# A change to a kernel

A Trainium2 kernel in raw Bass. Each change is traced through the code before it is run; then its result is given, and at the end why.

## The inputs

From the reference program:

~~~python
D_MODEL = 1024
BATCH = 1
SEQ = 256
DEPTH = 1
DEC_BATCH = 1
DEC_SEQ = 1024
PAST_LEN = 256
GRID_W = 64
N_HEADS = 8
HEAD_DIM = 64
V_DIM = 2 * HEAD_DIM
ATTN_WIDTH = N_HEADS * V_DIM
D_HYENA = D_MODEL // 2
HYENA_ORDER = 2
FILTER_EMB = 33
FILTER_HIDDEN = 64
D_FF = 4 * D_MODEL
ROPE_THETA = 10000.0
EPS = 1e-6
Q_BLOCK = 128
DECAY_TARGET = 1e-2
FAST_DECAY_PCT = 0.3
SLOW_DECAY_PCT = 1.5
Q_COLS = N_HEADS * 2 * HEAD_DIM
K_COLS = N_HEADS * 2 * HEAD_DIM
V_COLS = N_HEADS * V_DIM
HY_COLS = 3 * D_HYENA
GATE_COLS = 2 * D_MODEL
IN_COLS = Q_COLS + K_COLS + V_COLS + HY_COLS + GATE_COLS
SPLITS = (Q_COLS, Q_COLS + K_COLS, Q_COLS + K_COLS + V_COLS, Q_COLS + K_COLS + V_COLS + HY_COLS)
kernel_name = "diff_hyena_prefix_dit_step"
~~~

The reference program's inputs, by name, type and shape:

~~~text
x_prompt: float32 [1, 256, 1024]
x_sample: float32 [1, 1024, 1024]
cache_k: float32 [1, 1, 256, 8, 2, 64]
cache_v: float32 [1, 1, 256, 8, 128]
c: float32 [1, 1024]
c_ctx: float32 [1024]
w_ada: float32 [1, 1024, 6144]
b_ada: float32 [1, 6144]
norm1_g: float32 [1, 1024]
norm2_g: float32 [1, 1024]
w_in: float32 [1, 1024, 6656]
lam_q1: float32 [1, 64]
lam_k1: float32 [1, 64]
lam_q2: float32 [1, 64]
lam_k2: float32 [1, 64]
attn_subln_g: float32 [1, 128]
conv_w: float32 [1, 3, 1536]
conv_b: float32 [1, 1536]
filt_w1: float32 [1, 33, 64]
filt_b1: float32 [1, 64]
filt_w2: float32 [1, 64, 64]
filt_b2: float32 [1, 64]
filt_w3: float32 [1, 64, 2048]
filt_freq: float32 [1, 64]
hy_bias: float32 [1, 2, 512]
w_br_attn: float32 [1, 1024, 1024]
w_br_hy: float32 [1, 512, 1024]
w_out: float32 [1, 1024, 1024]
w_up: float32 [1, 1024, 4096]
w_down: float32 [1, 4096, 1024]
final_g: float32 [1024]
~~~

## The kernel

This version passes the check below. Parts that the changes do not touch are left out, as marked.

~~~python
from contextlib import ExitStack, contextmanager
import math
import numpy as np
import concourse.bass as bass
from concourse import mybir
F32 = mybir.dt.float32
F32R = mybir.dt.float32r
ALU = mybir.AluOpType
ACT = mybir.ActivationFunctionType
AX = mybir.AxisListType
P = 128
D = 1024
KD = D // P
CTX, LAT, PAST = 256, 1024, 256
T = CTX + LAT
TT = T // P
SEGS = [(0, CTX), (CTX, LAT)]
CHUNKS = [(0, 256), (256, 512), (768, 512)]
NC = len(CHUNKS)
BANKS = 2 * NC
HEADS, HD, VD = 8, 64, 128
CH = 512
CHT = CH // P
FF = 4 * D
# ... lines 25 to 27 left out
Q_U, K_U, U_U, G_U = 8, 8, 12, 16
# ... lines 29 to 42 left out
    def over(self, name, offset, shape, dt=F32):
        return self.nc.alloc_sbuf_tensor_at(f"{self.name}_{name}", shape, dt, offset=offset)
    def sem(self, name):
        self.sems.append(self.nc.alloc_semaphore(name=f"{self.name}_{name}"))
        return self.sems[-1]
# ... lines 48 to 59 left out
def products(pe, out, w_hi, w_lo, x_hi, x_lo, first, last, loose=False):
# ... lines 61 to 64 left out
    at, m = CHUNKS[c]
# ... lines 66 to 76 left out
def stage_heads(nc, g, h_hi, h_lo, ahead_at, ahead_hi, ahead_lo):
    WITH_ADA = ADA_U - FIRST_ADA
    ADA_AT = [2] * 2 + [1] * (N_QK - 2)
# ... lines 80 to 86 left out
        st.clears = True
        first_at = st.place()
# ... lines 89 to 130 left out
            def load(j):
                if j >= AHEAD + 2:
                    sp.wait_ge(lo_done, j - 1 - AHEAD)
                src = g.d["w_proj"][j // 2 + j % 2 * Q_U] if j < N_QK else g.d["w_v"][j - N_QK]
                sp.dma_start(raw[j % 2][:], src).then_inc(raw_in[j % 2], 16)
# ... lines 136 to 198 left out
            def weights(j):
                act.wait_ge(raw_in[j % 2], 16 * ((j - AHEAD) // 2 + 1))
                if QUARTERS <= j < N_QK + QUARTERS:
                    act.wait_ge(out_mm, NC * (j - QUARTERS + 1))
                elif j == N_QK + NB * QUARTERS - 1:
                    act.wait_ge(out_mm, QK_O + TT)
                elif j >= N_QK + QUARTERS:
                    act.wait_ge(quarter, j - N_QK - QUARTERS + 1)
                act.activation(w_hi[j % QUARTERS][:], raw[j % 2][:], ACT.Copy).then_inc(hi_done, 1)
# ... lines 208 to 239 left out
            def weights(j):
                pool.wait_ge(hi_done, j + 1 - AHEAD)
                pool.tensor_tensor(w_lo[j % QUARTERS][:], raw[j % 2][:], w_hi[j % QUARTERS][:], ALU.subtract
                                   ).then_inc(lo_done, 1)
# ... lines 244 to 353 left out
def stage_attention(nc, g, h_hi, h_lo, w_hi, w_lo, l0_all, ss_all):
    N = U_U + G_U
    OUTS = N * NC
# ... lines 357 to 368 left out
        first_at = st.place()
# ... lines 370 to 376 left out
        st.sb("first", [P, 4 * KD * P])
# ... lines 378 to 404 left out
            def load(j):
                if j >= AHEAD + 2:
                    sp.wait_ge(lo_done, j - 1 - AHEAD)
                sp.dma_start(raw[j % 2][:], g.d["w_proj"][N_QK + j]).then_inc(raw_in[j % 2], 16)
# ... lines 409 to 458 left out
            def weights(j):
                pool.wait_ge(hi_done, j + 1 - AHEAD)
                pool.tensor_tensor(w_lo[j % 2][:], raw[j % 2][:], w_hi[j % 2][:], ALU.subtract).then_inc(lo_done, 1)
# ... lines 462 to 546 left out
            def weights(j):
                act.wait_ge(raw_in[j % 2], 16 * ((j - AHEAD) // 2 + 1))
                if j >= 2:
                    act.wait_ge(out_mm, NC * (j - 1))
                act.activation(w_hi[j % 2][:], raw[j % 2][:], ACT.Copy).then_inc(hi_done, 1)
# ... lines 552 to 678 left out
LAT_FT, CTX_FT = LAT // P, CTX // P
FTILES = LAT_FT + CTX_FT
HALF_T = [LAT // 2 // P, CTX // 2 // P]
# ... lines 682 to 717 left out
def stage_head(nc, g, h_hi, h_lo, h_at):
# ... lines 719 to 722 left out
    RUN_AT = [x for x, (_, part) in enumerate(RUNS_OF) if part != "even"] + [R]
    EVENS = [sum(part == "even" for _, part in RUNS_OF[:x]) for x in range(R + 1)]
    POOL_LOWS = [1, 3, 5]
    N = CTX + LAT
# ... lines 727 to 736 left out
    OB = 5
    ROWS_FROM = ODD_UNITS - 1
    with stage(nc, "fd") as st:
        x_at = st.place()
        x_hi, x_lo = (st.sb(f"x{n}", [P, NL, CH], F32R) for n in ("hi", "lo"))
        xc_hi, xc_lo = (st.sb(f"xc{n}", [P, NX, CH], F32R) for n in ("hi", "lo"))
# ... lines 743 to 745 left out
        acc = st.sb("acc", [P, T])
        w_ada = [st.over("wada0", acc_at, [P, ADA_K, ADA_N]), st.sb("wada1", [P, ADA_K, ADA_N])]
        row_buf = st.over("adarow", acc_at + 4 * ADA_K * ADA_N, [P, ADA_N])
        row, half = 4 * T, 4 * CH
        at = h_at
# ... lines 751 to 771 left out
        at = x_at + 4 * NL * CH
# ... lines 773 to 797 left out
        (squared, token_sums, var_done, std_done, rstd_done, spread, r_done, xa_done, shifted, h_h, h_l) = (
            st.sem(x) for x in ("squared", "token_sums", "var_done", "std_done", "rstd_done", "spread", "r_done", "xa_done",
                                "shifted", "h_h", "h_l"))
# ... lines 801 to 804 left out
        row_in = [st.sem(f"row_in{k}") for k in range(KD)]
        tab_in = [st.sem(f"tab_in{s}") for s in range(TAB_SLOTS)]
        stored = [st.sem(f"stored{s}") for s in range(OB)]
# ... lines 808 to 1177 left out
            def square(k):
                act.wait_ge(*x_landed(k))
                act.activation(stream[k % STREAM][:], stream[k % STREAM][:], ACT.Square).then_inc(squared, 1)
# ... lines 1181 to 1477 left out
    first, L, tile = (CTX, LAT, tile) if tile < HALF_T[0] else (0, CTX, tile - HALF_T[0])
# ... lines 1479 to 1483 left out
    first, L, tile = (CTX, LAT, tile) if tile < HALF_T[0] else (0, CTX, tile - HALF_T[0])
    last = first + L - 1 - tile * P
# ... lines 1486 to 1502 left out
FWD_PAIR = [[0, 1, 2, 3, 0, 1, 2, 3, 0, 1], [1, 3, 2, 0, 1, 3, 2, 0, 1, 2]]
TOGETHER = 2
def stage_hyena(nc, g, z, v_at):
    JOBS = [(mirror, tile) for tile in range(HT) for mirror in range(2)]
    LAT_JOBS = 2 * HALF_T[0]
    with stage(nc, "hy") as st:
        early_at = st.place()
        e_hi, e_lo, o_hi, o_lo = (st.sb(x, [P, HT, CH], F32R) for x in ("ehi", "elo", "ohi", "olo"))
        x2 = st.over("x2", early_at, [P, CHT, T])
# ... lines 1512 to 1521 left out
        x1 = [st.over(f"x1{c}", spec_at + c * 4 * T, [P, T]) for c in range(2)] + [
            st.sb(f"x1{c}", [P, T]) for c in range(2, CHT)]
# ... lines 1524 to 1567 left out
        def _(pe):
# ... lines 1569 to 1614 left out
            for o in range(2):
# ... lines 1616 to 1634 left out
                for i in range(HT):
                    n = o * HT + i
                    if i < 2:
                        pair = 2 + n % 2
                        last = max(x for x in range(FTILES) if FWD_PAIR[o][x] == pair)
# ... lines 1640 to 1642 left out
                    for x, (q, half) in enumerate(PARTS):
                        hi, lo = (gs_hi, gs_lo) if half else (gc_hi, gc_lo)
# ... lines 1645 to 1816 left out
GATE1, SHIFT2, SCALE2, GATE2 = (n * KD for n in (2, 3, 4, 5))
SEG_OF = [0, 1, 1]
def stage_merge(nc, g, z, z_at, l0_all, ss_all, early_at, x2, o_first):
    K = HEADS + CHT
    N = HEADS * UNITS
    JOBS = [(m, tile) for tile in range(HT) for m in range(2)]
# ... lines 1823 to 1829 left out
    with stage(nc, "mg") as st:
        st.clears = True
        x2_at, first_at = early_at, early_at + 4 * CHT * T
        assert st.place() == early_at
        st.sb("early", [P, CHT * T + ON_Z * UNITS * VD])
# ... lines 1835 to 1861 left out
        hi_done, lo_done, sig, mm, gated, summed = (
            st.sem(x) for x in ("hi_done", "lo_done", "sig", "mm", "gated", "summed"))
# ... lines 1864 to 1869 left out
        def block_columns(n):
            cols = folded_columns(*JOBS[n])
# ... lines 1872 to 1903 left out
        def _(act):
            def weights(n):
                s = n % 2
                act.wait_ge(raw_in[s], 16 * (n // 2 + 1))
                if n >= 2:
                    act.wait_ge(mm, NC * (n - 1))
                act.activation(w_hi[s][:], raw[s][:], ACT.Copy).then_inc(hi_done, 1)
# ... lines 1911 to 1954 left out
        def _(pool):
            def weights(n):
                pool.wait_ge(hi_done, n + 1)
                pool.tensor_tensor(w_lo[n % 2][:], raw[n % 2][:], w_hi[n % 2][:], ALU.subtract).then_inc(lo_done, 1)
# ... lines 1959 to 1978 left out
        def _(pe):
# ... lines 1980 to 1994 left out
            def part(n, k, c):
# ... lines 1996 to 2032 left out
        def _(dve):
# ... lines 2034 to 2044 left out
            def lower(h):
                for i, (r, n) in enumerate(GROUP_OF):
                    q = h * G + i
                    cols = slice(r * P, (r + n) * P)
# ... lines 2049 to 2075 left out
            for n in range(KD):
                dve.wait_ge(sig, n + 1)
                for c, (at, m) in enumerate(CHUNKS):
                    dve.wait_ge(mm, n * NC + c + 1)
                    for h in range(2):
                        part = gate[n % 2][:, h, at:at + m]
                        a = dve.tensor_tensor(part, part, bank[h][c][:, 0:m], ALU.mult)
# ... lines 2083 to 2090 stand in the diff
OUT_BANKS = 5
GEMM_BANKS = 4
W_SLOTS = 4
GT = 4
GROUPS = FF // P // GT
PAIRS_UP = FF // P // 2
# ... lines 2097 to 2104 stand in the diff
    first = [(0, i, 0) for i in (5, 6, 3, 7, 4)]
# ... lines 2106 to 2114 stand in the diff
        last = i == GROUPS - 1
        if last:
            jobs += [(GT * i + n // 2, n, c) for c in C_ORDER for n in range(KD)]
        else:
            jobs += [(GT * i + n // 2, n, c) for n in range(KD) for c in range(NC)]
    return jobs
# ... lines 2121 to 2127 stand in the diff
    FIRST_LAST = len(DOWNS) - NC * KD
    UP_AT = {job: x for x, job in enumerate(UPS)}
    COPIED = {job: n + 1 for n, job in enumerate(x for x in EMPTIED if x[1] in (1, 5, 6))}
    RECTIFIED = {job: n + 1 for n, job in enumerate(x for x in EMPTIED if x[1] == 4)}
# ... lines 2132 to 2138 stand in the diff
        row = 4 * T
        g3_at, small_at, x_at = base + 8 * row, base + 8 * row + 4096, base + 9 * row
        first_at, second_at = x_at + KD * row, x_at + 2 * KD * row
        w_at = second_at + KD * row
        slot = 8 * KD * P
        assert rows_to == x_at and next_at == w_at + slot + 3 * slot // 2
        st.sb("space", [P, (w_at + 5 * slot - base) // 4])
# ... lines 2146 to 2152 stand in the diff
            return [st.over(f"{name}{x}", at + i * 4 * HK * w, [P, HK, w], dt)[:]
                    for i, x, dt in ((0, "hi", F32R), (1, "lo", F32R), (1, "whole", F32))]
        f = {}
        t_at = base
        for p, (c, d) in enumerate(PARTS_OF):
# ... lines 2158 to 2160 left out
            f["b22", p], f["t1", p] = (factor(f"{n}{p}", block_at[d] + i * size, w) for i, n in enumerate(("b22", "t1")))
            f["t2", p], f["t3", p] = (factor(f"{n}{p}", t_at + i * size, w) for i, n in enumerate(("t2", "t3")))
# ... lines 2163 to 2171 stand in the diff
        w_hi, w_lo = ([st.over(f"w{x}{s}", slot_at[s] + i * 4 * KD * P, [P, KD, P], F32R) for s in range(W_SLOTS)]
                      for i, x in enumerate(("hi", "lo")))
# ... lines 2174 to 2178 left out
        g_hi.append(st.over("ghi3", g3_at, [P, 1, HK, P], F32R))
        g_lo.append(st.over("glo3", g3_at + 4 * HK * P, [P, 1, HK, P], F32R))
# ... lines 2181 to 2189 stand in the diff
        bank = [st.bank(f"b{i}") for i in range(8)]
        up_bank = {1: bank[0:2], 6: bank[0:2], 7: bank[0:2], 4: bank[0:2], 2: bank[2:4], 5: bank[4:6], 3: bank[4:6]}
        down_bank = bank[2:6]
# ... lines 2193 to 2196 left out
        raw_in = [st.sem(f"raw_in{s}") for s in range(2)]
        x_in, hi_done, lo_done, m_h, m_l, mm, added, sq_done, summed, sums, var_done, std_done, rstd_done, diag_done = (
            st.sem(x) for x in ("x_in", "hi_done", "lo_done", "m_h", "m_l", "mm", "added", "sq_done", "summed", "sums",
# ... lines 2200 to 2212 stand in the diff
        def quad(c):
            at, m = QUADS[c]
            return slice(at, at + m)
        def columns(c):
            at, m = CHUNKS[c]
            return slice(at, at + m)
# ... lines 2219 to 2232 left out
        def up_cols(job):
            _, i, p = job
            return quad(PARTS_OF[p][i in (3, 7)])
# ... lines 2236 to 2252 stand in the diff
                if 3 <= j <= N_OUT + 1:
                    sp.wait_ge(lo_done, j - 2)
                elif N_OUT + 1 < j <= N_OUT + 2 * PAIRS_UP + 1:
                    q = (j - N_OUT) // 2 - 1
                    sp.wait_ge(sums_made, 4 * q + 4)
                    sp.wait_ge(gl_done, 4 * q + (4 if j % 2 else 1))
                elif j > N_OUT + 2 * PAIRS_UP + 1:
                    sp.wait_ge(lo_done, j - 2 - 2 * PAIRS_UP)
                sp.dma_start(raw[j % 2][:], g.d["w_tail"][source(j)]).then_inc(raw_in[j % 2], 16)
            def keep(n, cols, sem):
                sp.dma_start(g.x1[n, :, cols], x1[:, n, cols]).then_inc(sem, 16)
            def store_u(job):
# ... lines 2265 to 2269 left out
                cols = quad(p)
# ... lines 2271 to 2273 left out
            def load_u(group):
                s = group % 2
                if group >= 2:
                    sp.wait_ge(u_l, 2 * group - 2)
                    sp.wait_ge(u_l2, 2 * group - 2)
                for k in range(GT):
# ... lines 2280 to 2308 stand in the diff
                    load(N_OUT + 2 * q + 2)
                elif (i, p) == (5, 0 if q else 1):
                    load(N_OUT + 2 * q + 3)
                if job == (PAIRS_UP - 1, 5, 0):
                    sp.wait_ge(up_mm, UP_AT[PAIRS_UP - 1, 2, 1] + 1)
# ... lines 2314 to 2324 stand in the diff
            for j in range(3, N_DOWN):
                load(first + j)
                if j % GT == 3 and j // GT + 2 < GROUPS:
                    load_u(j // GT + 2)
# ... lines 2329 to 2335 stand in the diff
            def out_weights(j):
                if j >= N_OUT:
                    return
                act.wait_ge(*landed(j))
                if j == 2:
                    act.wait_ge(mm, LAST_OUT[0] + 1)
# ... lines 2342 to 2350 left out
            def down_weights(j):
                if j >= N_DOWN:
                    return
                act.wait_ge(*landed(N_OUT + 2 * PAIRS_UP + j))
                if j == 0:
                    act.wait_ge(gl_done, 4 * PAIRS_UP - 1)
                elif j < W_SLOTS:
                    act.wait_ge(up_mm, UP_AT[PAIRS_UP - 1, (2, 6, 7)[j - 1], 1] + 1)
                else:
                    act.wait_ge(down_mm, LAST_DOWN[j - W_SLOTS] + 1)
                act.activation(w_hi[j % W_SLOTS][:], raw[j % 2][:], ACT.Copy).then_inc(hi_done, 1)
# ... lines 2362 to 2380 stand in the diff
            def square(q):
                n, cols = sum_cols(q)
                act.wait_ge(added, adds_before_sum(q))
                if q == 0:
                    act.wait_ge(mm, LAST_OUT[1] + 1)
                if q >= 2:
                    act.wait_ge(summed, q - 1)
                act.activation(sq[q % 2][:, 0:cols.stop - cols.start], x1[:, n, cols], ACT.Square).then_inc(sq_done, 1)
            def deviation(q, at):
                norm = int(q >= NQ)
                act.wait_ge(var_done, q + 1)
                act.activation(std[:, norm, at], var[:, norm, at], ACT.Sqrt).then_inc(std_done, 1)
            def shift(c, k):
                act.wait_ge(xm_done, c * KD + k + 1)
                act.activation(x1[:, k, quad(c)], x1[:, k, quad(c)], ACT.Identity,
                               bias=g.mod[:, SHIFT2 + k, QUAD_SEG[c]:QUAD_SEG[c] + 1]).then_inc(shifted, 1)
# ... lines 2397 to 2401 left out
            def late_upper(name, p):
                d = PARTS_OF[p][1]
                hi, _, src = f[name, p]
                if name == "b22":
                    act.wait_ge(shifted, (d + 1) * KD)
                    src = x1[:, HK:KD, quad(d)]
                else:
                    act.wait_ge(t_made, 4 * p + ("t1", "t2", "t3", "t4").index(name) + 1)
                if name == "t4":
                    act.wait_ge(low["b22"], p + 1)
                act.activation(hi, src, ACT.Copy).then_inc(late_h, 1)
            def empty(job):
# ... lines 2414 to 2433 left out
                act.activation(tmp[:, int(i == 5), quad(p)], src, ACT.Copy).then_inc(copied, 1)
            def prepare(job):
# ... lines 2436 to 2438 left out
                elif (i, p) == (6, 1):
                    up_weights(q + 1, 1)
# ... lines 2441 to 2454 stand in the diff
                if y >= 2:
                    act.wait_ge(summed, SQ1 + y - 1)
# ... lines 2457 to 2463 stand in the diff
                if k == 2:
                    out_weights(1)
            for i, k in enumerate(M_LATE):
                for c in (2, 3):
                    act.activation(m_hi[c][:, k], m_row[k][:, quad(c)], ACT.Copy).then_inc(m_h, 1)
                if i in (1, 3):
                    out_weights(2 + i // 2)
            for n in range(KD):
                out_weights(n + W_SLOTS)
                square(n)
# ... lines 2474 to 2532 stand in the diff
                if LAST_DOWN[j] == x:
                    down_weights(j + W_SLOTS)
# ... lines 2535 to 2544 left out
        def _(pool):
            def weights(j):
                if j >= N_OUT + N_DOWN:
                    return
                pool.wait_ge(hi_done, j)
                hi, lo = weight_slot(j)
                s = j % 2
                pool.tensor_tensor(lo[:], raw[s][:], hi[:], ALU.subtract).then_inc(lo_done, 1)
            def up_weights(q, i):
# ... lines 2554 to 2558 left out
                elif i == 3:
                    src = raw[1][:, HK:].rearrange("p (h k) c -> p h k c", h=1)
# ... lines 2561 to 2571 stand in the diff
                    src = x1[:, HK:KD, quad(PARTS_OF[p][1])]
                elif name == "t1":
                    pool.wait_ge(t_made, 4 * p + 2)
                pool.wait_ge(late_h, 5 * p + at)
                pool.tensor_tensor(lo, src, hi, ALU.subtract).then_inc(low[name], 1)
            def lower_u(group):
                s = group % 2
                if group == 0:
                    pool.wait_ge(up_mm, UP_AT[PAIRS_UP - 1, 3, 1] + 1)
                elif group == 1:
                    for p in range(2):
                        for r in range(2):
                            pool.wait_ge(u_stored[r][p], 16 * PAIRS_UP)
                else:
                    pool.wait_ge(down_mm, LAST_DOWN[GT * (group - 1) - 1] + 1)
# ... lines 2587 to 2603 stand in the diff
            up_weights(0, 2)
            up_weights(0, 3)
# ... lines 2606 to 2625 left out
        def _(pe):
# ... lines 2627 to 2629 left out
            def out_part(x, k):
                j, n, c = OUTS[x]
                hi, lo = weight_slot(j)
                return products(pe, bank[x % OUT_BANKS][:, 0:QUADS[c][1]], hi[:, k], lo[:, k], m_hi[c][:, k],
                                m_lo[c][:, k], k == 0, k == KD - 1)
            def token_sums(norm, q, after, at):
                pe.wait_ge(summed, after)
                if q in (2, 3):
                    pe.wait_ge(var_done, q)
                total, dst = (facc, p_sum) if norm else (acc, norm_sum)
                for t in range(TT)[at]:
                    ins = pe.matmul(dst[:, t:t + 1], total[:, t * P:(t + 1) * P], g.ones[:, 0:1], start=True, stop=True)
                ins.then_inc(sums, 1)
            def spread_out(norm, q, at):
                pe.wait_ge(diag_done, q + 1)
                dst, src = (p_r[C_ORDER[q - NQ]], fdiag) if norm else (norm_bank[q], diag)
                m = (at.stop - at.start) * P
                pe.matmul(dst[:, 0:m], g.ones[:], src[:, at, :], start=True, stop=True).then_inc(spread, 1)
            def quad_tiles(c):
                return slice(QUADS[c][0] // P, (QUADS[c][0] + QUADS[c][1]) // P)
            def up(job):
# ... lines 2651 to 2676 left out
                hi, lo, _ = f[FACTOR[i], p]
# ... lines 2678 to 2686 left out
            def down(x):
# ... lines 2688 to 2690 left out
                group = j // GT
# ... lines 2692 to 2709 left out
            for x in range(2, len(OUTS)):
                j, n, c = OUTS[x]
                pe.wait_ge(lo_done, j)
                if x == 2 * KD:
                    pe.wait_ge(m_l, 4 * KD)
# ... lines 2715 to 2724 stand in the diff
                    token_sums(0, 1, SQ0, quad_tiles(1))
# ... lines 2726 to 2731 stand in the diff
                    token_sums(0, 3, SQ1, quad_tiles(3))
                elif job == (0, 2, 0):
# ... lines 2734 to 2745 left out
        def _(dve):
            def out_add(x):
                _, n, c = OUTS[x]
                dve.wait_ge(mm, x + 1)
                s = QUAD_SEG[c]
                dve.scalar_tensor_tensor(out=x1[:, n, quad(c)], in0=bank[x % OUT_BANKS][:, 0:QUADS[c][1]],
                                         scalar=g.mod[:, GATE1 + n, s:s + 1], in1=x1[:, n, quad(c)],
                                         op0=ALU.mult, op1=ALU.add).then_inc(added, 1)
            def sum_up(q):
# ... lines 2755 to 2761 stand in the diff
                    dve.tensor_tensor(acc[:, cols], acc[:, cols], src, ALU.add).then_inc(summed, 1)
            def scale_of(q, at):
# ... lines 2764 to 2772 left out
                ins.then_inc(diag_done, 1)
            def modulate(c, k):
# ... lines 2775 to 2783 stand in the diff
                c, d = PARTS_OF[p]
                top, bottom = x1[:, 0:HK], x1[:, HK:KD]
                t1, t2 = f["t1", p][2], f["t2", p][2]
                if name == "t1":
                    dve.wait_ge(shifted, d * KD + HK)
                    ins = dve.tensor_tensor(t1, top[:, :, quad(d)], top[:, :, quad(c)], ALU.subtract)
                elif name == "t3":
                    ins = dve.tensor_tensor(f["t3", p][2], bottom[:, :, quad(d)], top[:, :, quad(d)], ALU.subtract)
# ... lines 2792 to 2795 left out
                else:
                    dve.wait_ge(t_made, 4 * p + 2)
# ... lines 2798 to 2803 stand in the diff
                dve.tensor_tensor(lo, src, hi, ALU.subtract).then_inc(low[name], 1)
            def weight_sums(q):
                if q >= PAIRS_UP:
                    return
                for s in range(2):
                    dve.wait_ge(*landed(N_OUT + 2 * q + s))
# ... lines 2810 to 2822 left out
            def empty(job):
# ... lines 2824 to 2829 left out
                dve.wait_ge(up_mm, UP_AT[job] + 1)
                dve.wait_ge(copied, COPIED[q, {2: 1, 3: 6, 7: 5}[i], p])
                if q and i in (2, 7):
                    dve.wait_ge(u_stored[r][p], 16 * q)
                dve.tensor_tensor(out, up_bank[i][p][:, 0:w], tmp[:, r, quad(p)], ALU.add).then_inc(mixed, 1)
# ... lines 2835 to 2841 stand in the diff
                elif group == 1:
                    for p in range(2):
                        for r in range(2):
# ... lines 2845 to 2851 stand in the diff
                _, n, c = DOWNS[x]
                s, m = SEG_OF[c], CHUNKS[c][1]
                dve.wait_ge(down_mm, x + 1)
                if x < NC * KD:
# ... lines 2856 to 2863 stand in the diff
                if first:
                    dve.tensor_copy(facc[:, cols], fsq[:, y % 2, cols]).then_inc(summed, 1)
                else:
                    dve.wait_ge(summed, SQ1 + y)
                    dve.tensor_tensor(facc[:, cols], facc[:, cols], fsq[:, y % 2, cols], ALU.add).then_inc(summed, 1)
            def finish(b, k):
                c = C_ORDER[b]
# ... lines 2871 to 2877 stand in the diff
            for s in range(2):
# ... lines 2879 to 2898 left out
            sum_up(KD - 1)
# ... lines 2900 to 2946 stand in the diff
            late_lower("t2", 1, 3)
# ... lines 2948 to 2950 left out
            for job in EMPTIED[9:]:
# ... lines 2952 to 2959 stand in the diff
                    if x % (NC * KD) == 2 and j // GT + 1 < GROUPS:
# ... lines 2961 to 2978 left out
def build(nc, d, scratch="Internal"):
# ... lines 2980 to 2992 left out
    g.u, g.x1 = dram("s_u", (FF // P, P, T)), dram("s_x1", (KD, P, T))
    g.y, g.new_k, g.new_v = d["y"], d["new_k"], d["new_v"]
    with stage(nc, "all") as st:
# ... lines 2996 to 2999 left out
        g.n1, g.n2, g.fg = (st.sb(n, [P, KD]) for n in ("n1", "n2", "fg"))
        g.mod = st.sb("mod", [P, ADA_U, 2])
        g.subln, g.neg_lam = st.sb("subln", [P, 1]), st.sb("neglam", [P, 1])
        l0_all, ss_all = (st.sb(n, [P, HEADS * UNITS]) for n in ("l0", "ss"))
        with stage(nc, "h") as hs:
            h_at = hs.place()
            h_hi = hs.sb("hi", [P, KD, T], F32R)
            h_lo = hs.sb("lo", [P, KD, T], F32R)
            ahead = stage_head(nc, g, h_hi, h_lo, h_at)
            first = stage_heads(nc, g, h_hi, h_lo, *ahead)
            v_at = stage_attention(nc, g, h_hi, h_lo, *first, l0_all, ss_all)
        with stage(nc, "z") as zs:
            z_at = zs.place()
            z = [zs.sb(n, [P, HT, CH]) for n in ("F", "M")]
            early = stage_hyena(nc, g, z, v_at)
# ... lines 3015 to 3055 left out
def two_parts(a):
    a = np.ascontiguousarray(a, dtype=np.float32)
    hi = rounded(a)
# ... lines 3059 to 3129 left out
        "fg": tiles_T(i["final_g"]),
# ... lines 3131 to 3171 left out
~~~

## The check

Each version is built for the chip and then run in the instruction-level simulator with its race detector on. The run must end, and the outputs must be finite and agree with the reference within bounds. A version can fail by a data race, a semaphore race, a deadlock, NaN or inf, wrong values, a read of memory that it has not written, or a refusal by the build. The simulator fills memory that was never written with NaN and refuses most reads of bytes that still belong to an earlier tile.

## Change 1, to the kernel above

~~~diff
--- before.py
+++ after.py
@@ -2083,8 +2083,8 @@
                     a.then_inc(gated, 1)
     return m_row, first_at + 4 * T, next_at, next_raw, next_hi, next_lo
 C_ORDER = (1, 2, 0)
-QUADS = [(0, 256), (256, 384), (640, 256), (896, 384)]
-QUAD_SEG = [0, 1, 1, 1]
+QUADS = [(256, 384), (0, 256), (896, 384), (640, 256)]
+QUAD_SEG = [1, 0, 1, 1]
 NQ = len(QUADS)
 MID = T // 2
 PARTS_OF = [(0, 2), (1, 3)]
@@ -2097,8 +2097,8 @@
 HK = KD // 2
 def out_jobs():
     jobs = [(n, n, c) for n in range(KD) for c in (0, 1)]
-    jobs += [(KD + n, n, c) for n in range(KD - 2) for c in (2, 3)]
-    jobs += [(KD + n, n, c) for c in (2, 3) for n in (KD - 2, KD - 1)]
+    jobs += [(KD + n, n, 2) for n in range(KD)]
+    jobs += [(2 * KD + n, n, 3) for n in range(KD)]
     return jobs
 def up_products():
     begun = [(0, i, g) for i in (1, 2) for g in range(2)]
@@ -2106,9 +2106,10 @@
     early = [(1, 1, 0), (1, 2, 0)]
     second = [(0, i, 1) for i in (5, 6, 3, 7, 4)]
     rest = [(q, i, g) for q in range(1, PAIRS_UP) for i in (1, 2, 5, 6, 3, 7, 4) for g in range(2)]
-    order = begun + first + early + second + [x for x in rest if x not in early]
+    rest = [x for x in rest if x not in early]
+    last = [(PAIRS_UP - 1, i, g) for i in (1, 2, 5, 3, 6, 7, 4) for g in range(2)]
     parts = [(0, i, 0) for i in (1, 2, 5, 6, 3, 7, 4)] + early + [(0, i, 1) for i in (1, 2, 5, 6, 3, 7, 4)]
-    return order, parts + order[len(parts):]
+    return begun + first + early + second + rest[:-len(last)] + last, parts + rest
 def down_jobs():
     jobs = []
     for i in range(GROUPS):
@@ -2121,7 +2122,7 @@
 def stage_tail(nc, g, from_at, m_row, rows_to, next_at, next_raw, next_hi, next_lo):
     OUTS, DOWNS = out_jobs(), down_jobs()
     UPS, EMPTIED = up_products()
-    N_OUT = 2 * KD
+    N_OUT = 3 * KD
     N_DOWN = GT * GROUPS
     LAST_OUT = {j: x for x, (j, _, _) in enumerate(OUTS)}
     LAST_DOWN = {j: x for x, (j, _, _) in enumerate(DOWNS)}
@@ -2132,7 +2133,7 @@
     MIXED = {job: n + 1 for n, job in enumerate(x for x in EMPTIED if x[1] in (2, 3, 7))}
     GROUP_AT = {1: (0, 0), 2: (0, 1), 5: (1, 0), 6: (1, 1), 3: (2, 0), 7: (2, 1), 4: (3, 0)}
     M_LATE = [4, 5, 0, 1, 2, 3, 6, 7]
-    SQ0, SQ1 = KD, KD + KD - 2 + 4
+    SQ0, SQ1 = KD, 3 * KD
     with stage(nc, "tl") as st:
         base = st.place()
         assert base == from_at
@@ -2146,7 +2147,7 @@
         a = st.sb("a", [P, KD, 2])
         x1 = st.over("x1", x_at, [P, KD, T])
         xr = st.over("xr", x_at, [P, KD, T], F32R)
-        block_at = [first_at, first_at + KD * 8 * 256, second_at, second_at + KD * 8 * 256]
+        block_at = [first_at, first_at + KD * 8 * QUADS[0][1], second_at, second_at + KD * 8 * QUADS[2][1]]
         m_hi, m_lo = ([st.over(f"m{x}{c}", block_at[c] + i * 4 * KD * QUADS[c][1], [P, KD, QUADS[c][1]], F32R)
                        for c in range(NQ)] for i, x in enumerate(("hi", "lo")))
         def factor(name, at, w):
@@ -2163,9 +2164,11 @@
             t_at += 2 * size
             f["t4", p] = [x[:, HK:KD, QUADS[q][0]:QUADS[q][0] + w] for x, q in ((xr, d), (xr, c), (x1, c))]
         FACTOR = {1: "b11", 2: "b21", 5: "t1", 6: "t2", 3: "b22", 7: "t3", 4: "t4"}
-        sq = [st.over(f"sq{s}", base + 28672 + s * 4 * MID, [P, MID]) for s in range(2)]
-        acc = st.over("acc", base + 33792, [P, T])
-        diag = st.over("diag", base + 16384, [P, TT, P])
+        late_at = base + 2 * 8 * HK * QUADS[0][1]
+        diag = st.over("diag", late_at, [P, TT, P])
+        sq = [st.over(f"sq{s}", late_at + row + s * 4 * MID, [P, MID]) for s in range(2)]
+        acc = st.over("acc", late_at + 2 * row, [P, T])
+        assert late_at + 3 * row <= base + 8 * row
         var, std, rstd = (st.over(x, small_at + i * 96, [P, 2, TT]) for i, x in enumerate(("var", "std", "rstd")))
         raw = [st.over(f"raw{s}", w_at + s * 4 * KD * P, [P, KD, P]) for s in range(2)]
         slot_at = [w_at + slot * (1 + s) for s in range(W_SLOTS)]
@@ -2181,9 +2184,10 @@
         tmp = x1[:, 0:2]
         u_out = x1[:, 2:4]
         u_raw, u_hi, u_lo = ([st.over(f"{n}{s}", at[s], [P, GT, T], dt) for s in range(2)] for n, at, dt in (
-            ("ur", (first_at, second_at + GT * row), F32), ("uhi", (first_at + GT * row, x_at + GT * row), F32R),
+            ("ur", (first_at, base + GT * row), F32), ("uhi", (first_at + GT * row, x_at + GT * row), F32R),
             ("ulo", (second_at, x_at), F32R)))
-        x2 = st.over("x2", base, [P, KD, T])
+        x2 = [st.over(f"x2{k}", second_at + (HK + k) * row if k < HK else base + (k - HK) * row, [P, T])
+              for k in range(KD)]
         fsq = st.over("fsq", first_at, [P, 2, T])
         facc = st.over("facc", first_at + 2 * row, [P, T])
         fdiag = st.over("fdiag", first_at + 3 * row, [P, TT, P])
@@ -2200,13 +2204,13 @@
                                 "var_done", "std_done", "rstd_done", "diag_done"))
         spread, xm_done, shifted, first_h, first_l, t_made, late_h, a_done = (st.sem(x) for x in (
             "spread", "xm_done", "shifted", "first_h", "first_l", "t_made", "late_h", "a_done"))
-        half_out, quad_out = ([st.sem(f"{n}{s}") for s in range(2)] for n in ("half_out", "quad_out"))
+        x1_out = [st.sem(f"x1_out{s}") for s in range(3)]
         low = {n: st.sem(f"low_{n}") for n in ("b22", "t1", "t2", "t3", "t4")}
         gh_done, gl_done, sums_made, up_mm, copied, rectified, mixed, made, squared = (st.sem(x) for x in (
             "gh_done", "gl_done", "sums_made", "up_mm", "copied", "rectified", "mixed", "made", "squared"))
         u_stored = [[st.sem(f"u_stored{r}{p}") for p in range(2)] for r in range(2)]
         row_in = [st.sem(f"row_in{k}") for k in range(KD)]
-        u_in = [st.sem(f"u_in{s}") for s in range(2)]
+        u_in = [[st.sem(f"u_in{s}{k}") for k in range(GT)] for s in range(2)]
         u_h, u_l, u_l2, down_mm, f_added, scaled, stored = (
             st.sem(x) for x in ("u_h", "u_l", "u_l2", "down_mm", "f_added", "scaled", "stored"))
         block = st.block()
@@ -2236,17 +2240,11 @@
         def sum_cols(q):
             if q < SQ0:
                 return q, slice(0, MID)
-            q -= SQ0
-            if q < KD - 2:
-                return q, slice(MID, T)
-            q -= KD - 2
-            return KD - 2 + q % 2, quad(2 + q // 2)
+            return q % KD, quad(1 + q // KD)
         def adds_before_sum(q):
             if q < SQ0:
                 return 2 * q + 2
-            if q < SQ0 + KD - 2:
-                return 2 * q + 2
-            return 2 * KD + 2 * (KD - 2) + q - SQ0 - (KD - 2) + 1
+            return KD + q + 1
         @block.sync
         def _(sp):
             def load(j):
@@ -2280,29 +2278,31 @@
                     u = GT * group + k
                     for p in range(2):
                         sp.wait_ge(u_stored[u % 2][p], 16 * (u // 2 + 1))
-                    sp.dma_start(u_raw[s][:, k], g.u[u]).then_inc(u_in[s], 16)
+                    sp.dma_start(u_raw[s][:, k], g.u[u]).then_inc(u_in[s][k], 16)
+            def load_rows(rows):
+                for x in x1_out:
+                    sp.wait_ge(x, 16 * KD)
+                for k in rows:
+                    sp.dma_start(x2[k][:], g.x1[k]).then_inc(row_in[k], 16)
             load(1)
             sp.dma_start(x1[:], g.d["xT"].rearrange("k p t -> p k t")).then_inc(x_in, 16)
             for j in range(2, 6):
                 load(j)
             for n in range(KD):
                 sp.wait_ge(added, 2 * n + 2)
-                keep(n, slice(0, MID), half_out[0])
+                keep(n, slice(0, MID), x1_out[0])
                 load(n + 6)
-            for n in range(KD - 2):
-                sp.wait_ge(added, 2 * KD + 2 * n + 2)
-                keep(n, slice(MID, T), half_out[1])
-                if n + KD + 6 <= N_OUT + 1:
-                    load(n + KD + 6)
-            for i, c in enumerate((2, 3)):
-                sp.wait_ge(added, 2 * KD + 2 * (KD - 2) + 2 * i + 2)
-                for n in (KD - 2, KD - 1):
-                    keep(n, quad(c), quad_out[i])
-                if i == 0:
-                    for j in range(KD - 2 + KD + 6, N_OUT + 2):
-                        load(j)
+            for c in (2, 3):
+                for n in range(KD):
+                    sp.wait_ge(added, c * KD + n + 1)
+                    keep(n, quad(c), x1_out[c - 1])
+                    if (c - 1) * KD + n + 6 <= N_OUT + 1:
+                        load((c - 1) * KD + n + 6)
             for job in UPS:
                 q, i, p = job
+                if (q, i, p) == (PAIRS_UP - 1, 3, 0):
+                    sp.wait_ge(up_mm, UP_AT[PAIRS_UP - 1, 3, 1] + 1)
+                    load_rows(range(HK))
                 if i in (3, 4):
                     store_u(job)
                 if (i, p) == (2, 1):
@@ -2314,11 +2314,7 @@
                     load_u(0)
                 elif job == (PAIRS_UP - 1, 7, 1):
                     sp.wait_ge(up_mm, UP_AT[PAIRS_UP - 1, 7, 1] + 1)
-                    for h in range(2):
-                        sp.wait_ge(half_out[h], 16 * (KD - 2 * h))
-                        sp.wait_ge(quad_out[h], 32)
-                    for k in range(KD):
-                        sp.dma_start(x2[:, k], g.x1[k]).then_inc(row_in[k], 16)
+                    load_rows(range(HK, KD))
             first = N_OUT + 2 * PAIRS_UP
             load(first + 2)
             load_u(1)
@@ -2329,7 +2325,7 @@
             for j, c in enumerate(C_ORDER):
                 for k in range(KD):
                     sp.wait_ge(scaled, j * KD + k + 1)
-                    sp.dma_start(g.y[k, :, columns(c)], x2[:, k, columns(c)]).then_inc(stored, 16)
+                    sp.dma_start(g.y[k, :, columns(c)], x2[k][:, columns(c)]).then_inc(stored, 16)
             sp.wait_ge(stored, 16 * NC * KD)
         @block.scalar
         def _(act):
@@ -2362,19 +2358,17 @@
             def up_weights(q, i):
                 if q >= PAIRS_UP:
                     return
+                if q == 0 and i < 3:
+                    act.wait_ge(mm, LAST_OUT[N_OUT - 3 + i] + 1)
                 if i == 0:
                     act.wait_ge(*landed(N_OUT + 2 * q))
                     src = raw[0][:].rearrange("p (h k) c -> p h k c", h=2)
-                    if q == 0:
-                        act.wait_ge(mm, LAST_OUT[N_OUT - 3] + 1)
                 elif i == 3:
                     act.wait_ge(*landed(N_OUT + 2 * q + 1))
                     src = raw[1][:, HK:].rearrange("p (h k) c -> p h k c", h=1)
                 else:
                     act.wait_ge(sums_made, 4 * q + 2 * i)
                     src = sums_w[:, 2 * i - 2:2 * i]
-                    if q == 0:
-                        act.wait_ge(mm, len(OUTS))
                 if q:
                     act.wait_ge(up_mm, UP_AT[q - 1, (2, 6, 7, 4)[i], 1] + 1)
                 act.activation(g_hi[i][:], src, ACT.Copy).then_inc(gh_done, 1)
@@ -2441,14 +2435,14 @@
                 elif (i, p) == (4, 1):
                     up_weights(q + 1, 2)
                     up_weights(q + 1, 3)
-            def split_u(group):
+            def split_u(group, part=None):
                 s = group % 2
                 if group == 1:
                     act.wait_ge(up_mm, len(UPS))
                 elif group >= 2:
                     act.wait_ge(down_mm, LAST_DOWN[GT * (group - 1) - 1] + 1)
-                act.wait_ge(u_in[s], 16 * GT * (group // 2 + 1))
-                for k in range(GT):
+                for k in range(GT) if part is None else part:
+                    act.wait_ge(u_in[s][k], 16 * (group // 2 + 1))
                     act.activation(u_hi[s][:, k], u_raw[s][:, k], ACT.Copy).then_inc(u_h, 1)
             def final_square(y, n, cols):
                 act.wait_ge(f_added, FIRST_LAST + y + 1)
@@ -2457,7 +2451,7 @@
                 elif y == 0:
                     act.wait_ge(u_l, 2 * GROUPS - 2)
                     act.wait_ge(u_l2, 2 * GROUPS - 2)
-                act.activation(fsq[:, y % 2, cols], x2[:, n, cols], ACT.Square).then_inc(sq_done, 1)
+                act.activation(fsq[:, y % 2, cols], x2[n][:, cols], ACT.Square).then_inc(sq_done, 1)
             for k in range(KD):
                 for c in (0, 1):
                     act.activation(m_hi[c][:, k], m_row[k][:, quad(c)], ACT.Copy).then_inc(m_h, 1)
@@ -2474,59 +2468,72 @@
             at = [slice(c.start // P, c.stop // P) for c in map(quad, range(NQ))]
             deviation(0, at[0])
             deviation(1, at[1])
+            out_weights(KD + W_SLOTS)
+            out_weights(KD + W_SLOTS + 1)
             for k in range(KD):
                 shift(0, k)
-            out_weights(KD + W_SLOTS)
+            out_weights(KD + W_SLOTS + 2)
             for h in range(2):
                 first_upper(0, h)
             for k in range(KD):
                 shift(1, k)
-            out_weights(KD + W_SLOTS + 1)
+            out_weights(KD + W_SLOTS + 3)
             for h in range(2):
                 first_upper(1, h)
-            for n in range(KD - 2):
+            square(SQ0)
+            square(SQ0 + 1)
+            out_weights(2 * KD)
+            square(SQ0 + 2)
+            for n in range(3, KD):
                 square(SQ0 + n)
-                if n in (0, 1):
-                    out_weights(KD + W_SLOTS + 2 + n)
-            up_weights(0, 0)
-            for q in range(2):
-                square(SQ0 + KD - 2 + q)
-            deviation(2, at[2])
-            square(SQ0 + KD)
-            for k in range(KD):
-                shift(2, k)
-                if k == 5:
-                    square(SQ0 + KD + 1)
+                if n < 6:
+                    out_weights(2 * KD + n - 2)
+            for j in range(4):
+                out_weights(2 * KD + W_SLOTS + j)
+                if j == 0:
+                    deviation(2, at[2])
+                elif j >= 2:
+                    for k in range(4 * j - 8, 4 * j - 4):
+                        shift(2, k)
+                square(2 * KD + j)
             late_upper("b22", 0)
             late_upper("t1", 0)
-            deviation(3, at[3])
+            square(2 * KD + 4)
+            up_weights(0, 0)
+            late_upper("t2", 0)
+            square(2 * KD + 5)
+            late_upper("t3", 0)
+            square(2 * KD + 6)
             up_weights(0, 1)
-            late_upper("t2", 0)
-            late_upper("t3", 0)
             late_upper("t4", 0)
+            square(2 * KD + 7)
             up_weights(0, 2)
             up_weights(0, 3)
+            deviation(3, at[3])
             empty((0, 1, 0))
             for k in range(KD):
                 shift(3, k)
+                if k == 4:
+                    empty((0, 5, 0))
+            empty((0, 6, 0))
             late_upper("b22", 1)
-            empty((0, 5, 0))
             prepare((0, 5, 0))
-            empty((0, 6, 0))
             late_upper("t1", 1)
             late_upper("t2", 1)
             empty((0, 4, 0))
+            late_upper("t3", 1)
             empty((1, 1, 0))
-            late_upper("t3", 1)
             late_upper("t4", 1)
             for job in EMPTIED[9:]:
                 empty(job)
                 prepare(job)
                 if job == (PAIRS_UP - 1, 5, 1):
                     down_weights(0)
-                    split_u(0)
                     down_weights(1)
-            down_weights(2)
+                    split_u(0, (0, 1))
+                elif job == (PAIRS_UP - 1, 6, 1):
+                    split_u(0, (2, 3))
+                    down_weights(2)
             down_weights(3)
             split_u(1)
             for x, (j, n, c) in enumerate(DOWNS):
@@ -2561,11 +2568,6 @@
                 else:
                     src = sums_w[:, 2 * i - 2:2 * i]
                 pool.tensor_tensor(g_lo[i][:], src, g_hi[i][:], ALU.subtract).then_inc(gl_done, 1)
-            def first_lower(p, h):
-                c = PARTS_OF[p][0]
-                hi, lo, _ = f["b21" if h else "b11", p]
-                pool.wait_ge(first_h, 2 * p + h + 1)
-                pool.tensor_tensor(lo, x1[:, HK * h:HK * h + HK, quad(c)], hi, ALU.subtract).then_inc(first_l, 1)
             def late_lower(name, p, at):
                 hi, lo, src = f[name, p]
                 if name == "b22":
@@ -2587,17 +2589,10 @@
                 for k in (1, 3):
                     pool.wait_ge(u_h, GT * group + k + 1)
                     pool.tensor_tensor(u_lo[s][:, k], u_raw[s][:, k], u_hi[s][:, k], ALU.subtract).then_inc(u_l, 1)
-            for j in range(1, KD + W_SLOTS):
+            for j in range(1, N_OUT):
                 weights(j)
-            for h in range(2):
-                first_lower(0, h)
-            weights(KD + W_SLOTS)
-            for h in range(2):
-                first_lower(1, h)
-            for j in range(KD + W_SLOTS + 1, N_OUT):
-                weights(j)
+            late_lower("b22", 0, 1)
             up_weights(0, 0)
-            late_lower("b22", 0, 1)
             late_lower("t1", 0, 2)
             up_weights(0, 1)
             late_lower("t3", 0, 4)
@@ -2715,10 +2710,6 @@
                 out_free(x)
                 for k in range(KD):
                     ins = out_part(x, k)
-                    if (x, k) == (len(OUTS) - 2, 5):
-                        token_sums(0, 2, SQ0 + KD, quad_tiles(2))
-                    elif (x, k) == (len(OUTS) - 1, 1):
-                        spread_out(0, 2, quad_tiles(2))
                 ins.then_inc(mm, 1)
                 if x == 2 * KD:
                     token_sums(0, 0, SQ0, quad_tiles(0))
@@ -2726,6 +2717,10 @@
                 elif x == 2 * KD + 1:
                     spread_out(0, 0, quad_tiles(0))
                     spread_out(0, 1, quad_tiles(1))
+                elif x == 3 * KD:
+                    token_sums(0, 2, 2 * KD, quad_tiles(2))
+                elif x == 3 * KD + 1:
+                    spread_out(0, 2, quad_tiles(2))
             for job in UPS:
                 up(job)
                 if job == (0, 1, 1):
@@ -2755,7 +2750,7 @@
                 _, cols = sum_cols(q)
                 dve.wait_ge(sq_done, q + 1)
                 src = sq[q % 2][:, 0:cols.stop - cols.start]
-                if q in (0, SQ0):
+                if q in (0, KD, 2 * KD):
                     dve.tensor_copy(acc[:, cols], src).then_inc(summed, 1)
                 else:
                     dve.wait_ge(summed, q)
@@ -2775,9 +2770,7 @@
                 s, m = QUAD_SEG[c], QUADS[c][1]
                 if k == 0:
                     dve.wait_ge(spread, c + 1)
-                    dve.wait_ge(half_out[c // 2], 16 * (KD if c < 2 else KD - 2))
-                elif c >= 2 and k == KD - 2:
-                    dve.wait_ge(quad_out[c - 2], 32)
+                    dve.wait_ge(x1_out[max(c - 1, 0)], 16 * KD)
                 dve.scalar_tensor_tensor(out=x1[:, k, quad(c)], in0=x1[:, k, quad(c)], scalar=a[:, k, s:s + 1],
                                          in1=norm_bank[c][:, 0:m], op0=ALU.mult, op1=ALU.mult).then_inc(xm_done, 1)
             def tokens(name, p):
@@ -2798,6 +2791,10 @@
                     dve.wait_ge(first_l, 2 * p + 2)
                     ins = dve.tensor_tensor(bottom[:, :, quad(c)], bottom[:, :, quad(c)], t2, ALU.subtract)
                 ins.then_inc(t_made, 1)
+            def first_lower(p, h):
+                hi, lo, _ = f["b21" if h else "b11", p]
+                dve.wait_ge(first_h, 2 * p + h + 1)
+                dve.tensor_tensor(lo, x1[:, HK * h:HK * h + HK, quad(p)], hi, ALU.subtract).then_inc(first_l, 1)
             def late_lower(name, p, at):
                 hi, lo, src = f[name, p]
                 dve.wait_ge(late_h, 5 * p + at)
@@ -2835,7 +2832,7 @@
                 dve.wait_ge(mixed, MIXED[job])
                 dve.scalar_tensor_tensor(out=out, in0=out, scalar=0.0, in1=out, op0=ALU.max, op1=ALU.mult
                                          ).then_inc(made, 1)
-            def lower_u(group):
+            def lower_u(group, part=(0, 2)):
                 s = group % 2
                 if group == 0:
                     dve.wait_ge(up_mm, UP_AT[PAIRS_UP - 1, 3, 1] + 1)
@@ -2845,7 +2842,7 @@
                             dve.wait_ge(u_stored[r][p], 16 * PAIRS_UP)
                 else:
                     dve.wait_ge(down_mm, LAST_DOWN[GT * (group - 1) - 1] + 1)
-                for k in (0, 2):
+                for k in part:
                     dve.wait_ge(u_h, GT * group + k + 1)
                     dve.tensor_tensor(u_lo[s][:, k], u_raw[s][:, k], u_hi[s][:, k], ALU.subtract).then_inc(u_l2, 1)
             def down_add(x):
@@ -2856,8 +2853,8 @@
                     dve.wait_ge(row_in[n], 16)
                 else:
                     dve.wait_ge(f_added, x - NC * KD + 1)
-                dve.scalar_tensor_tensor(out=x2[:, n, columns(c)], in0=down_bank[x % GEMM_BANKS][:, 0:m],
-                                         scalar=g.mod[:, GATE2 + n, s:s + 1], in1=x2[:, n, columns(c)],
+                dve.scalar_tensor_tensor(out=x2[n][:, columns(c)], in0=down_bank[x % GEMM_BANKS][:, 0:m],
+                                         scalar=g.mod[:, GATE2 + n, s:s + 1], in1=x2[n][:, columns(c)],
                                          op0=ALU.mult, op1=ALU.add).then_inc(f_added, 1)
             def final_sum(y, cols, first):
                 dve.wait_ge(sq_done, SQ1 + y + 1)
@@ -2871,7 +2868,7 @@
                 m = CHUNKS[c][1]
                 if k == 0:
                     dve.wait_ge(spread, NQ + b + 1)
-                dve.scalar_tensor_tensor(out=x2[:, k, columns(c)], in0=x2[:, k, columns(c)], scalar=g.fg[:, k:k + 1],
+                dve.scalar_tensor_tensor(out=x2[k][:, columns(c)], in0=x2[k][:, columns(c)], scalar=g.fg[:, k:k + 1],
                                          in1=p_r[c][:, 0:m], op0=ALU.mult, op1=ALU.mult).then_inc(scaled, 1)
             def quad_tiles(c):
                 return slice(QUADS[c][0] // P, (QUADS[c][0] + QUADS[c][1]) // P)
@@ -2900,47 +2897,58 @@
             scale_of(0, quad_tiles(0))
             scale_of(1, quad_tiles(1))
             out_add(2 * KD)
+            out_add(2 * KD + 1)
             for k in range(KD):
                 modulate(0, k)
-            for x in range(2 * KD + 1, 2 * KD + 3):
-                out_add(x)
+            out_add(2 * KD + 2)
             for k in range(KD):
                 modulate(1, k)
-            for n in range(1, KD - 2):
-                if n > 1:
-                    out_add(2 * KD + 2 * n)
-                out_add(2 * KD + 2 * n + 1)
-                sum_up(SQ0 + n - 1)
-            sum_up(SQ0 + KD - 3)
-            weight_sums(0)
-            late = len(OUTS) - 4
-            out_add(late)
-            out_add(late + 1)
-            sum_up(SQ0 + KD - 2)
-            sum_up(SQ0 + KD - 1)
+            out_add(2 * KD + 3)
+            for h in range(2):
+                first_lower(0, h)
+            sum_up(SQ0)
+            out_add(2 * KD + 4)
+            sum_up(SQ0 + 1)
+            for h in range(2):
+                first_lower(1, h)
+            for n in range(5, KD):
+                out_add(2 * KD + n)
+                sum_up(SQ0 + n - 3)
+            for q in range(2 * KD - 3, 2 * KD):
+                sum_up(q)
+            out_add(3 * KD)
             scale_of(2, quad_tiles(2))
-            out_add(late + 2)
-            for k in range(KD):
-                modulate(2, k)
-                if k == 2:
-                    sum_up(SQ0 + KD)
-                elif k == 5:
-                    out_add(late + 3)
-            sum_up(SQ0 + KD + 1)
+            for n in (1, 2):
+                out_add(3 * KD + n)
+                sum_up(2 * KD + n - 1)
+                for k in range(4 * n - 4, 4 * n):
+                    modulate(2, k)
+            out_add(3 * KD + 3)
+            sum_up(2 * KD + 2)
             tokens("t1", 0)
-            scale_of(3, quad_tiles(3))
+            out_add(3 * KD + 4)
+            sum_up(2 * KD + 3)
             tokens("t2", 0)
             tokens("t3", 0)
+            out_add(3 * KD + 5)
+            sum_up(2 * KD + 4)
             tokens("t4", 0)
+            weight_sums(0)
+            out_add(3 * KD + 6)
+            sum_up(2 * KD + 5)
             late_lower("t2", 0, 3)
+            sum_up(2 * KD + 6)
+            late_lower("t4", 0, 5)
+            out_add(3 * KD + 7)
+            sum_up(2 * KD + 7)
+            scale_of(3, quad_tiles(3))
             for k in range(KD):
                 modulate(3, k)
                 if k == 3:
-                    late_lower("t4", 0, 5)
+                    empty((0, 2, 0))
             tokens("t1", 1)
             tokens("t2", 1)
             tokens("t3", 1)
-            empty((0, 2, 0))
             empty((0, 3, 0))
             empty((0, 7, 0))
             tokens("t4", 1)
@@ -2952,8 +2960,10 @@
                 empty(job)
                 if job[1:] == (2, 1) and job[0]:
                     weight_sums(job[0] + 1)
-                if job == (PAIRS_UP - 1, 3, 1):
-                    lower_u(0)
+                if job == (PAIRS_UP - 1, 2, 1):
+                    lower_u(0, (0,))
+                elif job == (PAIRS_UP - 1, 7, 1):
+                    lower_u(0, (2,))
             for x in range(len(DOWNS)):
                 j, n, c = DOWNS[x]
                 if x < FIRST_LAST:
~~~

### Trace

1. The hunks, roughly in the diff's order.
 - `QUADS`, `QUAD_SEG`: columns 256–640, 0–256, 896–1280, 640–896; segments 1, 0, 1, 1.
 - `out_jobs`: three weight passes. `N_OUT` becomes 24 and `SQ1` 24; `len(OUTS)` stays 32.
 - `up_products`: in the last pair (q=15), PE does 3 before 6; `EMPTIED` keeps 6 before 3.
 - `block_at`, `late_at`, `diag`, `sq`, `acc`: new addresses.
 - `u_raw[1]` moves to `base + GT*row`; `x2` becomes eight rows, four above `second_at`, four at `base`.
 - `x1_out[3]` replaces `half_out`/`quad_out`; `u_in` is per slot and k.
 - `sum_cols`, `adds_before_sum`: per-quad sums.
 - SP: new keep loops, and `load_rows` in two halves.
 - ACT: `up_weights` waits, `split_u(group, part)`, reordered schedule, `down_weights(0..2)` inside the `EMPTIED` loop.
 - Pool loses `first_lower`, DVE gains it. PE moves quad 2's sums. DVE is reordered and `lower_u` is split.

2. Spaces. `row` = 5120. Blocks 0 and 1 take 24576 + 16384 = 40960 = 8 rows, and blocks 2 and 3 the same. The t2/t3 factors take 24576 for p=0 and 16384 for p=1, so `late_at` = base+24576 is where p=1 begins. `diag`, `sq` and `acc` end at base+39936, within 40960. They lie under t2/t3 of p=1, first written by `tokens("t2", 1)`, after `modulate(3, k)` has waited `spread` 4. PE's reads of `acc` and `diag` precede that. This overlay holds.

3. Output weights. x = 16+n uses job 8+n, x = 24+n uses job 16+n, so `LAST_OUT[j]` = j+8 for j ≥ 8. ACT calls 4..11, then 12, 13, 14, 15, 16, 17..19 and 20..23: each once, in order. SP loads 6..13, 14..21 and 22..25. Load 25 waits `lo_done` 23, which Pool's `weights(23)` meets. `source` and `weight_slot` are left out; 24 keeps 16's parity and its remainder modulo `W_SLOTS`.

4. Sums. q=8 covers quad 2 after `added` 17, and q=16 quad 3 after `added` 25; these match x=16 and x=24. PE asks `summed` 16 at x=24, and DVE's `sum_up(15)` stands before `out_add(24)`. ACT's `out_weights(20)` needs `mm` 25, which x=24 gives before the sums, so `deviation(2)` is reached. `sum_up(23)` needs `square(23)`, which follows `late_upper("t4", 0)`; that needs `low["b22"]` from Pool, whose `late_lower("b22", 0, 1)` comes straight after the weights. No cycle here.

5. Keeps and moved lowers. Each `x1_out[s]` receives 8 increments of 16, which `modulate` and `load_rows` ask as 128. `first_lower` on DVE waits `first_h` 1 to 4; ACT gets there once `modulate(0)` and `modulate(1)` are issued, both earlier on DVE. Its increments to `first_l` reach 4, what `tokens("t4", 1)` asks.

6. Does `up_weights(0, i)` overwrite weights in use? The waits become `mm` 30, 31, 32 for jobs 21, 22, 23, which have slots 1, 2, 3. `weight_sums(0)` stands after `out_add(29)`, hence after `mm` 30, while job 20 in slot 0 ended at 29. Closed.

7. Last pair, memory. Rows `x2[0..3]` cover second_at+20480 to 40960: the tail of t1 of p=0, and b22, t1 of p=1. `load_rows(range(HK))` waits for `UP_AT[15, 3, 1] + 1`; 5 and 3 are done by then. Rows 4..7 cover base to base+20480 (t2, t3 of p=0) and wait for (15,7,1). `u_raw[1]` begins at base+20480 and is loaded later on SP. No overlap is live.

8. Last pair, ACT. `EMPTIED` for q=15 runs 1, 2, 5, 6, 3, 7, 4, each for p=0 and 1. At (15,5,1) ACT runs `down_weights(0)` and `(1)`: landed(56), landed(57). SP issues load 57 at (5,0), and load 56 before it, so both arrive. `split_u(0, (0, 1))` needs `u_in[0][0..1]`, from `load_u(0)` at job (15,5,0). This passes, and DVE's `lower_u(0, (0,))` at (15,2,1) can wait for `u_h` 1 and PE's (15,3,1): PE needs only ACT's copies of 5 for those banks.

9. At (15,6,1) ACT runs `split_u(0, (2, 3))` and then `down_weights(2)`. That begins with `act.wait_ge(*landed(N_OUT + 2 * PAIRS_UP + j))`, i.e. landed(58). Who loads 58? Inside SP's `for job in UPS` the loads are `load(N_OUT + 2 * q + 2)` and `load(N_OUT + 2 * q + 3)`, which for q=15 are 56 and 57. The next is `load(first + 2)` with `first` = 56, printed after the loop.

10. Can SP leave the loop? `if i in (3, 4): store_u(job)` runs for (15,4,0) and (15,4,1), the last two of `UPS`. The body of `store_u` is partly left out, but it sends the u tile produced from product 4, so it must wait for that tile. Product 4 is emptied on ACT: the ACT list has `empty((0, 4, 0))`, `RECTIFIED` counts jobs with `x[1] == 4`, and DVE's explicit list has only 2, 3 and 7. In ACT's loop (15,4,0) and (15,4,1) come after (15,6,1), so ACT must first get past `down_weights(2)`.

11. The cycle: ACT waits for raw weight 58; SP issues it only after storing (15,4,1); that tile needs ACT's `empty((15, 4, 1))`, queued behind the wait. The Trainium skill states that ScalarE's queue is strict FIFO, so the later empties cannot overtake. Previously `down_weights(2)` stood after the whole `EMPTIED` loop, so the order was open.

12. Could `raw_in[0]` reach that count otherwise? Even-numbered loads end at 56 before the loop exits, and `down_weights(0)` consumes that one. The definition of `landed` is left out, but the visible `16 * (...)` use elsewhere and `.then_inc(raw_in[j % 2], 16)` give one increment per load. If its count were too low, ACT would have read the old tile in the passing version too.

13. Weighing: no earlier race was found in the printed lines; the riskiest overlays (steps 2 and 7) are closed by `spread` and `up_mm` waits. The wait in step 9 is fixed by program order on two queues and stops every schedule. The forecast is a deadlock near the end of the up products.

Verdict before the run: it deadlocks (chance of passing: 4 in 100).

### Result

The version deadlocked.

~~~text
DeadlockException: Deadlock detected!
simulate(): machine quiescent with 31 timeline(s) still parked — deadlock:
  core 0 I-17019: parked on SemWait { wait: SyncWait { sync_type: semaphore, id: 109, ant_name: Some("tl_squared"), wait_mode: sem_ge_imm, wait_value: Some(31), wait_reg: None }, receive_overhead_ns: 0 }
  core 0 I-18144: parked on SemWait { wait: SyncWait { sync_type: semaphore, id: 181, ant_name: Some("tl_raw_in0"), wait_mode: sem_ge_imm, wait_value: Some(464), wait_reg: None }, receive_overhead_ns: 4 }
  core 0 I-18584: parked on SemWait { wait: SyncWait { sync_type: semaphore, id: 184, ant_name: Some("tl_hi_done"), wait_mode: sem_ge_imm, wait_value: Some(26), wait_reg: None }, receive_overhead_ns: 35 }
  core 0 I-22794: parked on SemWait { wait: SyncWait { sync_type: semaphore, id: 134, ant_name: Some("tl_f_added"), wait_mode: sem_ge_imm, wait_value: Some(3), wait_reg: None }, receive_overhead_ns: 29 }
[cut]
~~~

## Trying a fix

Steps 9 to 11 found it: `tl_hi_done` 26 is Pool awaiting `down_weights(2)`, `tl_raw_in0` 464 likely load 58, and `tl_squared` 31 likely `store_u` for (15,4,0). The message is cut. Load 58 must precede the product-4 stores; moving it on SP keeps the early `down_weights(2)`.

~~~diff
--- before.py
+++ after.py
@@ -2316,6 +2316,6 @@
                     sp.wait_ge(up_mm, UP_AT[PAIRS_UP - 1, 7, 1] + 1)
                     load_rows(range(HK, KD))
+                    load(N_OUT + 2 * PAIRS_UP + 2)
             first = N_OUT + 2 * PAIRS_UP
-            load(first + 2)
             load_u(1)
             for j in range(3, N_DOWN):
~~~

Load 58 now follows the wait for (15,7,1), which needs only ACT's copies of product 6, ahead of `down_weights(2)`. Its own wait, `lo_done` 24, needs `down_weights(0)` and Pool's lowering, both already reached, and protects `raw[0]`. The number of loads is unchanged, and load 59 stays behind load 58. The remaining risk is a fault in the down products that the deadlock hid, such as the moved `x2` rows or `u_raw[1]`; their printed bounds hold. Chance of passing: 87 in 100.

The patched version passed the check.

The run confirms the cure in the simulator (the patched version was not run on a chip). `down_weights(2)` keeps its early place; SP's product-4 stores of pair 15 now also wait for `lo_done` 24. Placing `down_weights(2)` below the loop, where it stood before the change, would also open the order (not run), so "must precede" holds only while it stays early. "needs only ACT's copies" is false: (15,7,1) also needs PE's earlier products, and PE's wait for the copies stands in left-out lines of `up`; only the bank pair that products 6 and 7 share in `up_bank` is printed. `store_u`'s wait was guessed at left-out lines.

## Why change 1 failed

Program order on two queues decides the case, with the skill page's strict FIFO on ScalarE: a wait that heads a queue holds back all work behind it. Before the change, ACT issued every empty of the last pair ahead of the wait in `down_weights(2)`, so SP's stores could finish first. By these a chip would hang too (not run).

The trace in hindsight. The forecast was right, by the real cause. Steps 9 to 11 decided it. Step 10 inferred `store_u`'s wait from left-out lines; the parked `tl_squared` supports it, though the line that raises that semaphore is left out, and likely places SP's stop at (15, 4, 0), one job before the (15, 4, 1) that step 11 used. Step 12 left `landed` open; SP's first load is `load(1)`, so its even loads from 2 to 58 number 29, and 29 × 16 is the parked 464 of `tl_raw_in0`, which is load 58. Steps 3, 4 and 6 also lean on left-out `source`, `out_weights` or `weight_slot` lines. The patched version's pass suggests no fault in the overlays of steps 2 and 7, in the simulator only.

To carry over. When a wait is moved earlier in one engine's program, find the instruction that meets it and check whether the issuing queue must first pass a wait that depends, directly or through other engines, on work placed behind the moved one.
